# A change to a kernel

A Trainium2 kernel in Tile. Each change is traced through the code before it is run; then its result is given, and at the end why.

## The inputs

From the reference program:

~~~python
D_MODEL = 1024
BATCH = 1
SEQ = 1024
DEPTH = 1
DEC_BATCH = 8
DEC_SEQ = 1
PAST_LEN = 2048
PAGE_SIZE = 128
HEAD_DIM = 64
HEADS_PER_GROUP = 4
DIL_GROUPS = ((128, 1), (512, 4), (2048, 16))
N_HEADS_A = HEADS_PER_GROUP * len(DIL_GROUPS)
D_ATTN = N_HEADS_A * HEAD_DIM
D_GMLP = 512
GMLP_GROUPS = 4
GMLP_GROUP_DIM = D_GMLP // GMLP_GROUPS
CHUNK = 128
D_FF = 2816
N_ADA = 9
EPS = 1e-6
IN_SPLITS = (D_ATTN, 2 * D_ATTN, 3 * D_ATTN, 3 * D_ATTN + D_GMLP, 3 * D_ATTN + 2 * D_GMLP,
             3 * D_ATTN + 2 * D_GMLP + D_MODEL)
D_IN = 3 * D_ATTN + 2 * D_GMLP + 2 * D_MODEL
kernel_name = "hybrid_dilated_attn_gmlp_macaron_decode"
_first_inputs = setup_inputs
_narrow_inputs = setup_inputs
~~~

The reference program's inputs, by name, type and shape:

~~~text
x_prompt: float32 [1, 1024, 1024]
x_sample: float32 [8, 1, 1024]
c_prompt: float32 [1, 1024]
c_sample: float32 [8, 1024]
cache_kv_g0: float32 [1, 8, 128, 2, 4, 64]
cache_kv_g1: float32 [1, 8, 512, 2, 4, 64]
cache_kv_g2: float32 [1, 8, 2048, 2, 4, 64]
ada_w: float32 [1, 1024, 9216]
ada_b: float32 [1, 9216]
norm_g: float32 [1, 3, 1024]
ffn1_up: float32 [1, 1024, 5632]
ffn1_down: float32 [1, 2816, 1024]
w_in: float32 [1, 1024, 5376]
w_branch_a: float32 [1, 768, 1024]
w_branch_b: float32 [1, 512, 1024]
w_out: float32 [1, 1024, 1024]
v_ln_g: float32 [1, 512]
v_ln_b: float32 [1, 512]
w_spatial: float32 [1, 4, 128, 128]
b_spatial: float32 [1, 4, 128]
ffn2_up: float32 [1, 1024, 5632]
ffn2_down: float32 [1, 2816, 1024]
final_g: float32 [1024]
~~~

## The kernel

This version passes the check below. Parts that the changes do not touch are left out, as marked.

~~~python
from collections import deque
from contextlib import ExitStack
import numpy as np
import concourse.bass as bass
from concourse import mybir
from concourse._compat import with_exitstack
FT = mybir.dt.float32
FR = mybir.dt.float32r
AF = mybir.ActivationFunctionType
ALU = mybir.AluOpType
AX = mybir.AxisListType
D = 1024
# ... lines 13 to 15 left out
NT = NP + NS
# ... lines 17 to 19 left out
QW = 258
PW = 516
# ... lines 22 to 24 left out
COL = dict(q=0, k=768, v=1536, u=2304, vb=2816, ga=3328, gb=4352)
# ... lines 26 to 34 left out
    same = (i[None, :] // 64) == (i[:, None] // 64)
# ... lines 36 to 43 left out
class Wt:
    def __init__(self, hi, lo, wc):
        self.hi, self.lo, self.wc = hi, lo, wc
    def at(self, k, j):
        o = k * self.wc + j * 128
        return self.hi[:, o:o + 128], self.lo[:, o:o + 128]
@with_exitstack
def trunk(ctx: ExitStack, tc, a, o):
    nc = tc.nc
    P = 128
    PSUM = bass.MemoryType.PSUM
    mm_f = nc.tensor.matmul
    cpool = ctx.enter_context(tc.tile_pool(name="c", bufs=1))
    qp = ctx.enter_context(tc.tile_pool(name="q", bufs=16))
    rawp = ctx.enter_context(tc.tile_pool(name="raw", bufs=2))
    hip = ctx.enter_context(tc.tile_pool(name="hi", bufs=4))
    lop = ctx.enter_context(tc.tile_pool(name="lo", bufs=4))
    tp = ctx.enter_context(tc.tile_pool(name="t", bufs=7))
    sp = ctx.enter_context(tc.tile_pool(name="s", bufs=4))
    dp = ctx.enter_context(tc.tile_pool(name="d", bufs=1, space=bass.MemoryType.DRAM))
# ... lines 64 to 69 left out
    def qb(dt=FT, name="qb"):
        return qp.tile([P, 2064], dt, tag="q", name=nm(name))
    def four(t):
        return t.rearrange("p (k t) -> p k t", k=4)
    def rows2(t):
        return t.rearrange("p (k t) -> p k t", k=2)
    def tt(dt=FT):
        return tp.tile([P, PW], dt, tag="t", name=nm("t"))
    def two(t):
        return t[:, :PW].rearrange("p (q t) -> p q t", q=2)
    def ends(t, n=4):
        return t.rearrange("p k (q t) -> p k q t", q=2)[:, :, :, 256:]
    def small(n=8):
        return sp.tile([P, 8], FT, tag="s8", name=nm("s"), bufs=6)[:, :n]
    PSB = psp.tile([P, 8, 512], FT, name="PSB")
# ... lines 85 to 91 left out
        q.rotate(-1)
        return PSB[:, i:i + 2, :] if use == "two" else PSB[:, i, :]
    def ps_pt():
        return bank("pt")
    def ps_pv():
        return bank("pv")
    def ps_ms():
        return bank("ms")
# ... lines 100 to 106 stand in the diff
    dealing(**START)
    hi_q, lo_q, smp_q, ada_q = deque(), deque(), deque(), deque()
    pace = [2, 4]
    clock = [0]
    def step(q):
        while q:
            try:
                next(q[0])
# ... lines 115 to 118 left out
    def tick():
        beat[0] += 1
        for g in list(hi_q):
            try:
                next(g)
            except StopIteration:
                hi_q.remove(g)
        if beat[0] % pace[0] == 0:
            step(lo_q)
        if beat[0] % pace[1] == 1:
            step(smp_q)
        step(ada_q)
# ... lines 131 to 134 left out
    for g in range(3):
        n = (LS[g] - 1) * 512
        for b in range(NS):
# ... lines 138 to 143 left out
            for i in range(parts):
                w = rows // parts
                copies.append((t[i * w:(i + 1) * w], s[i * w:(i + 1) * w]))
    def pump_copy():
        if copies:
            t, s = copies.popleft()
            nc.sync.dma_start(t, s)
    slabs, ops = [], []
    def add_slab(src, nk, cols, nw):
        ids = []
        for j in range(nw):
            ids.append(len(ops))
# ... lines 156 to 162 stand in the diff
    marks = deque()
    def open_stretch():
        st["upto"], st["last"] = marks.popleft()
        fill_loads()
    def fill_loads():
        while st["load"] < min(st["upto"], st["free"] + 2):
            i = st["load"]
            sl = slabs[i]
            raw = rawp.tile([P, 2048], FT, tag="raw", name=nm("raw"))
            nc.sync.dma_start(raw[:, :sl["nk"] * sl["cols"]].rearrange("p (k c) -> p k c", k=sl["nk"]), sl["src"])
            raws[i] = raw
            born[i] = clock[0]
            st["load"] += 1
    def advance():
        i, s = ops[st["op"]]
        sl = slabs[i]
        raw = raws[i]
# ... lines 180 to 182 left out
        hi = hip.tile([P, 1024], FR, tag="hi", name=nm("hi"))
        lo = lop.tile([P, 1024], FR, tag="lo", name=nm("lo"))
        v = raw[:, :nk * cols].rearrange("p (k c) -> p k c", k=nk)[:, :, s * wc:(s + 1) * wc]
        h3 = hi[:, :n].rearrange("p (k c) -> p k c", k=nk)
        l3 = lo[:, :n].rearrange("p (k c) -> p k c", k=nk)
        nc.scalar.activation(h3, v, AF.Copy)
        nc.vector.tensor_tensor(l3, v, h3.bitcast(FT), op=ALU.subtract)
        wts_[st["op"]] = Wt(hi, lo, wc)
        st["op"] += 1
        sl["left"] -= 1
        if not sl["left"]:
            del raws[i]
            st["free"] += 1
            fill_loads()
    def pump():
# ... lines 198 to 204 stand in the diff
        while st["op"] <= i:
            advance()
        return wts_[i]
    def mm_chunk(w, j, K, act, c):
        ps = bank("mm")[:, :QW]
        wt = get_wt(w)
        for k in range(K):
            wh, wl = wt.at(k, j)
# ... lines 213 to 216 left out
            if k in (2, 5) and k < K - 1:
                tick()
        return ps
    def mm_pair(w, j, K, act, p, qs=(0, 1)):
        ps = bank("two")[:, :, :QW]
        wt = get_wt(w)
        for k in range(K):
            wh, wl = wt.at(k, j)
            ah, al = act(k, p)
            for q in qs:
                h, l = ah[:, q * QW:(q + 1) * QW], al[:, q * QW:(q + 1) * QW]
                mm_f(ps[:, q, :], wh, h, start=(k == 0), stop=False)
                mm_f(ps[:, q, :], wh, l, start=False, stop=False)
                mm_f(ps[:, q, :], wl, h, start=False, stop=(k == K - 1))
# ... lines 231 to 247 stand in the diff
        nc.sync.dma_start(t, ada_w[:, half * 4:half * 4 + 4, grp * 512:(grp + 1) * 512])
        return t
    ada0, xin, XT = {}, {}, {}
    def load_ada0(grp, *halves):
        for half in halves or (0, 1):
            ada0[grp, half] = ada_load(grp, half)
    def load_x(t):
        if t % 2 == 0:
            xin[t // 2] = rows2(qb(name="xin"))
# ... lines 257 to 273 stand in the diff
    nc.vector.memset(nhalf, -0.5)
    MOD = cpool.tile([P, 72, 9], FT, name="MOD")
    ph = cpool.tile([P, 2048], FT, name="ph")
    RT = ph[:, 512:616]
    STT = cpool.tile([P, 3, 8, 2, 4], FT, name="STT")
    SST = cpool.tile([P, 3, 2, 2], FT, name="SST")
    QSG = [cpool.tile([P, 2, 3, 8], FT, name=f"QSG{i}") for i in range(3)]
    XS = cpool.tile([P, 8, 8], FT, name="XS")
    def rest(n):
        for _ in range(n):
            yield
    scf = ph[:, 256:512].rearrange("p (k t) -> p k t", k=8)
# ... lines 286 to 289 left out
    def ada_stream():
        todo = [(g, h) for g in range(4, 18) for h in range(2)]
        got = {n: ada_load(*todo[n]) for n in range(2)}
        yield from rest(10)
        for n, (grp, half) in enumerate(todo):
            r = got.pop(n)
# ... lines 296 to 301 left out
            if half == 1:
                hi_q.append(ada_fin(grp))
            yield from rest(15)
    def ada_fin(grp):
        ps = ada_ps.pop(grp)
        e = tt()
        nc.scalar.activation(e[:, :512], ps, AF.Copy)
# ... lines 309 to 317 left out
        nc.vector.tensor_reduce(mv, qv[:, :, :9], axis=AX.X, op=ALU.add)
        nc.vector.tensor_tensor(mv, mv, RT[:, n0:n0 + 4, None].to_broadcast([P, 4, 9]), op=ALU.add)
        m = grp // 2
        if m % 3 == 1:
            g0 = 72 + (m // 3) * 8 + (grp % 2) * 4
            nc.vector.scalar_tensor_tensor(mv, mv, 1.0, RT[:, g0:g0 + 4, None].to_broadcast([P, 4, 9]),
                                           op0=ALU.add, op1=ALU.mult)
        elif m % 3 == 2:
            f = 0.5 if m == 5 else 0.25
            nc.vector.tensor_scalar(mv, mv, f, None, op0=ALU.mult)
# ... lines 328 to 333 left out
    def silu_c():
# ... lines 335 to 340 left out
        nc.vector.memset(ph[:, 256:512], 0.0)
        qv = q[:, :128].rearrange("p (k t) -> p k t", k=8)[:, :, :9]
        th = tt()
        t3 = th[:, :72].rearrange("p (k t) -> p k t", k=8)
        nc.scalar.activation(t3, qv, AF.Tanh, scale=0.5)
        nc.vector.scalar_tensor_tensor(t3, t3, 1.0, qv, op0=ALU.add, op1=ALU.mult)
        nc.vector.tensor_scalar(scf[:, :, :9], t3, 0.5, None, op0=ALU.mult)
    def row_stat(row, w, ss, n):
        for h in range(2):
            e = tt()
            v = row[:, h * 512:(h + 1) * 512]
            if h:
                nc.vector.scalar_tensor_tensor(e[:w, :512], v, 1.0, v, op0=ALU.mult, op1=ALU.mult,
# ... lines 354 to 356 left out
    def row_rstd(ss, w, i, n):
        r = R0[:w, i:i + n]
        nc.vector.tensor_tensor(r, ss[:w, :n], ss[:w, 4:4 + n], op=ALU.add)
        nc.vector.tensor_scalar(r, r, 1.0 / D, EPS, op0=ALU.mult, op1=ALU.add)
        nc.gpsimd.tensor_tensor(r, r, nhalf[:w, :n], op=ALU.pow)
    BLOCKS = [(0, 128), (128, 128), (QW, 128), (QW + 128, 128), (256, 2), (QW + 256, 2)]
    accp = {}
    def stat_add(row, k, key, place, alone=False):
        if k == 0:
            accp[key] = [place]
            nc.scalar.activation(place, row, AF.Square)
            return
        s = tt()[:, :row.shape[-1]]
        nc.scalar.activation(s, row, AF.Square)
        if alone:
            accp[key].append(s)
# ... lines 373 to 379 stand in the diff
        ms = ps_ms()
        s, r = small(), small()
        for i, (b, w) in enumerate(blks):
            for n, t in enumerate(parts):
                mm_f(ms[:w, i:i + 1], t[:, b:b + w], ones, start=(n == 0), stop=(n == len(parts) - 1))
        full = sum(w == 128 for b, w in blks)
        for i0, i1, w in ((0, full, 128), (full, len(blks), 2)):
            nc.vector.tensor_scalar(s[:w, i0:i1], ms[:w, i0:i1], 1.0 / D, EPS, op0=ALU.mult, op1=ALU.add)
            nc.gpsimd.tensor_tensor(r[:w, i0:i1], s[:w, i0:i1], nhalf[:w, :i1 - i0], op=ALU.pow)
        yield from rest(then)
        return [r[:w, i:i + 1] for i, (b, w) in enumerate(blks)]
    waiting = set()
    def require(p):
        while any(w[1] == p for w in waiting):
            for g in list(hi_q):
# ... lines 395 to 449 stand in the diff
        for v, (b, w) in zip(rs, BLOCKS):
            mm_f(PSB[:, b0 + b // QW, b % QW:b % QW + w], v.to_broadcast([w, 128]), ident[:w, :w], start=True, stop=True)
        pb = PSB[:, b0:b0 + 2, :QW]
        sh, gp = 24 * i, 24 * i + 8
        ts = tt()[:, :32].rearrange("p (k q t) -> p k q t", k=8, q=2)
        for h in range(2):
            u = ts[:, 4 * h:4 * h + 4]
            mod = lambda n: MOD[:, n + 4 * h:n + 4 * h + 4, 1 + 4 * p:5 + 4 * p].rearrange("p k (q t) -> p k q t", q=2)
            nc.vector.tensor_tensor(u, ends(x[h]), pb[:, None, :, 256:].to_broadcast([P, 4, 2, 2]), op=ALU.mult)
            nc.vector.tensor_tensor(u, u, mod(gp), op=ALU.mult)
            nc.vector.tensor_tensor(u, u, mod(sh), op=ALU.add)
            for k in range(4 * h, 4 * h + 4):
                v = x[h][:, k % 4]
                nc.vector.scalar_tensor_tensor(two(v), two(v), MOD[:, gp + k, 0:1], pb, op0=ALU.mult, op1=ALU.mult)
# ... lines 464 to 466 left out
        yield from (blend if blocks else split_rows)(p, slow)
    def push_norm(i, p, b0, blocks):
        waiting.add((i, p))
        def go():
            yield from pair_norm(i, p, b0, blocks, 1 if p == 0 else 0)
            waiting.discard((i, p))
        hi_q.append(go())
    def keep_x(p, dst):
        for h in range(2):
            nc.sync.dma_start(dst[:, 4 * h:4 * h + 4, p * PW:(p + 1) * PW], XT[p][h])
    class Up:
        ACC = (0, 1, 0, 2, 0, 2, 1)
        AHEAD = 6
        def __init__(self, w, dst):
# ... lines 481 to 483 left out
            self.n, self.next = 7 * NF, 0
            self.raw, self.wt, self.tmp = {}, {}, {}
        def load(self, n):
            if n < NF:
                r = rawp.tile([P, 2048], FT, tag="raw", name=nm("raw"))
                for h in range(2):
                    nc.sync.dma_start(r[:, h * 1024:(h + 1) * 1024].rearrange("p (k c) -> p k c", k=8),
                                      self.w[:, :, h * DFF + n * 128:h * DFF + (n + 1) * 128])
                self.raw[n] = r
        def take(self, s):
            if s >= self.n:
                return
# ... lines 496 to 502 stand in the diff
                f(a1, b1, a1, op=ALU.subtract)
            elif j == 3:
                f(a2, a2, a1, op=ALU.subtract)
                f(a1, b2, a1, op=ALU.subtract)
            self.wt[s] = w, src
        def split(self, s):
            if 0 <= s < self.n:
                w, src = self.wt[s]
                nc.scalar.activation(w[:, :512], src, AF.Copy)
                nc.vector.tensor_tensor(w[:, 512:], src, w[:, :512].bitcast(FT), op=ALU.subtract)
        def prepare(self, s):
            while self.next <= s:
                self.split(self.next - 1)
                self.take(self.next)
                self.next += 1
        def product(self, i, j, halves_):
            w, _ = self.wt[7 * i + j]
            if 1 in halves_:
                del self.wt[7 * i + j]
            go = dict(skip_group_check=True)
            for p in halves_:
                out = PSB[:, 2 * self.ACC[j] + p, :QW]
                for kk in range(4):
                    wh, wl = w[:, kk * 128:(kk + 1) * 128], w[:, 512 + kk * 128:512 + (kk + 1) * 128]
                    h = OPS[p][j]
                    ah, al = h[:, kk * QW:(kk + 1) * QW], h[:, 1032 + kk * QW:1032 + (kk + 1) * QW]
# ... lines 529 to 531 left out
                    if kk % 2:
                        tick()
        def finish(self, i, j, pairs):
            both = len(pairs) == 2
            acc = lambda x: PSB[:, 2 * x:2 * x + 2, :QW] if both else PSB[:, 2 * x + pairs[0], :QW]
            new = lambda: two(tt()) if both else tt()[:, :QW]
# ... lines 538 to 541 left out
            def gate(v):
                u = new()
                nc.scalar.activation(u, v, AF.Tanh, scale=0.5)
                nc.vector.scalar_tensor_tensor(u, u, 1.0, v, op0=ALU.add, op1=ALU.mult)
                return u
            if j == 0:
                t["a"] = new()
                nc.scalar.activation(t["a"], acc(0), AF.Copy)
            elif j == 1:
                nc.vector.tensor_tensor(t["a"], t["a"], acc(1), op=ALU.add)
                t["u"] = gate(t.pop("a"))
            elif j == 2:
                t["b"] = new()
                nc.scalar.activation(t["b"], acc(0), AF.Copy)
            elif j == 3:
                t["c"] = new()
                nc.scalar.activation(t["c"], acc(2), AF.Copy)
            elif j == 4:
                t["d"] = new()
                nc.scalar.activation(t["d"], acc(0), AF.Copy)
                nc.vector.tensor_tensor(t["c"], t["c"], acc(0), op=ALU.add)
# ... lines 563 to 575 stand in the diff
                for j in range(7):
                    self.prepare(min(7 * i + j + self.AHEAD, self.n if n else 7))
                    if j == 2 and n != 1:
                        self.load(i + 2)
                    if n < 2 and j == 0:
                        require(pairs[0])
                    self.product(i, j, pairs)
                    self.finish(i, j, pairs)
                    hook(n, j)
    class Down:
        FIRST = [sum(PARTS[:i]) for i in range(len(PARTS))]
        def __init__(self, wd, src, res, gate, samples):
# ... lines 588 to 590 left out
            for i0, n in zip(self.FIRST, PARTS):
                if n == 4:
                    s = add_slab(wd[:, i0:i0 + 4, :512], 4, 512, 2) + add_slab(wd[:, i0:i0 + 4, 512:], 4, 512, 2)
                    self.plan.append([(s[m // 2], m % 2) for m in range(8)])
                else:
                    s = add_slab(wd[:, i0:i0 + n, :], n, 1024, 2)
                    self.plan.append([(s[m // 4], m % 4) for m in range(8)])
        def rows(self, tiles, i):
            if PARTS[i] == 4:
                return [four(t) for t in tiles]
# ... lines 601 to 604 left out
        def load(self, i):
            if i < len(PARTS):
                self.raw[i] = self.rows([qb(name="g") for _ in range(self.count(i))], i)
                for p in range(2):
                    nc.gpsimd.dma_start(self.raw[i][p], self.src[:, self.FIRST[i]:self.FIRST[i] + PARTS[i],
                                                                 p * PW:(p + 1) * PW])
        def split(self, i, wait):
            yield from rest(wait)
            self.hl[i] = [self.rows([qb(FR, "g") for _ in range(self.count(i))], i) for _ in range(2)]
            raw = self.raw.pop(i)
            for p in range(2):
                for k in range(0, PARTS[i], 2):
                    hi, lo = (self.hl[i][z][p][:, k:k + 2] for z in range(2))
                    v = raw[p][:, k:k + 2]
                    nc.scalar.activation(hi, v, AF.Copy)
                    yield
                    nc.vector.tensor_tensor(lo, v, hi.bitcast(FT), op=ALU.subtract)
                    yield
        def hook(self, n, j, turns):
            if n == turns - 2 and j == 2:
                self.load(0)
            if n < turns - 1:
                return
            if j == 0:
                for _ in self.split(0, 0):
                    pass
            elif j == 1:
                open_stretch()
                self.load(1)
            elif j == 2:
                for p in range(2):
                    XT[p] = [four(qb(name="x")) for h in range(2)]
                for h in range(2):
                    for p in range(2):
                        src, x = self.res[:, 4 * h:4 * h + 4, p * PW:(p + 1) * PW], XT[p][h]
# ... lines 640 to 642 left out
                        for q in range(2):
                            nc.gpsimd.dma_start(x[:, :, q * QW:q * QW + 256], src[:, :, q * QW:q * QW + 256])
# ... lines 645 to 648 left out
            elif j == 5:
                self.load(2)
                advance()
        def job(self, i, m, p, qs, then):
            w, j = self.plan[i][m]
            act = lambda k, p: tuple(self.hl[i][z][p][:, k] for z in range(2))
            def f():
                ps = mm_pair(w, j, PARTS[i], act, p, qs)[:, qs[0]:qs[-1] + 1]
                x = two(XT[p][m // 4][:, m % 4])[:, qs[0]:qs[-1] + 1]
                g = self.gate + m
                nc.vector.scalar_tensor_tensor(x[:, :, :256], ps[:, :, :256], MOD[:, g, 0:1], x[:, :, :256],
                                               op0=ALU.mult, op1=ALU.add)
# ... lines 661 to 664 left out
                nc.vector.tensor_tensor(s, ps[:, :, 256:], mod, op=ALU.mult)
                nc.vector.tensor_tensor(x[:, :, 256:], s, x[:, :, 256:], op=ALU.add)
                then(m, p, qs)
            return [w], f
        def run(self, then, final):
            dealing(**LOWER)
            ahead = None
            for i in range(len(PARTS)):
                if ahead in hi_q:
                    hi_q.remove(ahead)
                    for _ in ahead:
# ... lines 676 to 679 left out
                ahead = self.split(i + 1, 6 if i == 0 else 0)
                hi_q.append(ahead)
                if i:
                    self.load(i + 2)
                run([self.job(i, m, p, (0, 1), lambda *_: None) for n in range(0, 8, 2) for p in range(2) for m in (n, n + 1)])
    g_d = dp.tile([P, NF, NT], FT, name="g_d")
    xs_d = dp.tile([P, 8, NT], FT, name="xs_d")
    x2_d = dp.tile([P, 8, NT], FT, name="x2_d")
    up1, down1 = Up(a["ffn1_up"], g_d), Down(a["ffn1_down"], g_d, xs_d, 16, XS)
    win = a["w_in"][0].rearrange("(k p) c -> p k c", p=128)
    def in_slab(col, n=1):
        return add_slab(win[:, :, col:col + 128 * n], 8, 128 * n, n)
    p_qkv = []
    for s in range(6):
        p_qkv.append([in_slab(COL[x] + s * 128)[0] for x in ("v", "k", "q")])
    p_ga = sum((in_slab(COL["ga"] + i * 128, 2) for i in range(0, 8, 2)), [])
    p_gb = sum((in_slab(COL["gb"] + i * 128, 2) for i in range(0, 4, 2)), [])
    p_vb = in_slab(COL["vb"], 2) + in_slab(COL["vb"] + 256, 2)
    p_u = in_slab(COL["u"], 2) + in_slab(COL["u"] + 256, 2)
    p_gb += sum((in_slab(COL["gb"] + i * 128, 2) for i in range(4, 8, 2)), [])
    wbb = a["w_branch_b"][0].rearrange("(k p) c -> p k c", p=128)
    p_bb = []
    for m in range(0, 8, 4):
        w = add_slab(wbb[:, :, m * 128:m * 128 + 512], 4, 512, 2)
        p_bb += [(w[0], 0), (w[0], 1), (w[1], 0), (w[1], 1)]
# ... lines 705 to 711 stand in the diff
    load_ada0(0, 1)
# ... lines 713 to 723 stand in the diff
    def raw_x(t):
        row = xin[t // 2][:, t % 2, :1024]
        c0 = PW * (t // 4) + BLOCKS[t % 4][0]
        for h in range(2):
            q = bank("tr")
# ... lines 729 to 747 stand in the diff
            nc.tensor.transpose(q[:, k * 8:(k + 1) * 8], srow[:, k * 128:(k + 1) * 128], ident[:8, :8])
        nc.vector.tensor_copy(XS, q[:, :64].rearrange("p (k t) -> p k t", k=8))
        ss = small()
        row_stat(srow, 8, ss, 0)
        row_rstd(ss, 8, 8, 1)
        e = tt()
        nc.vector.tensor_scalar(e[:8, 64:72], ident[:8, :8], R0[:8, 8:9], None, op0=ALU.mult)
        q = ps_pt()
        for k in range(8):
            mm_f(q[:, k * 8:(k + 1) * 8], srow[:, k * 128:(k + 1) * 128], e[:8, 64:72], start=True, stop=True)
        SXT[0] = v = e[:, :64].rearrange("p (k t) -> p k t", k=8)
        nc.vector.tensor_copy(v, q[:, :64].rearrange("p (k t) -> p k t", k=8))
    def sample_norm(h):
        v = SXT[0][:, 4 * h:4 * h + 4]
        nc.vector.tensor_tensor(v, v, MOD[:, 8 + 4 * h:12 + 4 * h, 1:9], op=ALU.mult)
        for p in range(2):
            c = 4 * p
            nc.vector.tensor_tensor(ends(XT[p][h]), v[:, :, c:c + 4].rearrange("p k (q t) -> p k q t", q=2),
                                    MOD[:, 4 * h:4 * h + 4, 1 + c:5 + c].rearrange("p k (q t) -> p k q t", q=2), op=ALU.add)
    def scaled(p, k):
        q = bank("nx")
        for n in range(4):
            mm_f(q[:, n * 128:(n + 1) * 128], xin[2 * p + n // 2][:, n % 2, k * 128:(k + 1) * 128],
                 DG[p][:, n * 128:(n + 1) * 128], start=True, stop=True)
        return q
    def modulate(p, k, q):
        nc.scalar.activation(two(XT[p][k // 4][:, k % 4])[:, :, :256], q.rearrange("p (q t) -> p q t", q=2), AF.Identity,
                             bias=MOD[:, k, 0:1], scale=MOD[:, 8 + k, 0:1])
    def steps(g, n=99):
        for _ in range(n):
            if next(g, 0) == 0:
                return
    silu_c()
    mods = {g: first_mods(g) for g in range(4)}
    fins = {g: ada_fin(g) for g in range(4)}
    steps(mods[0])
# ... lines 784 to 792 stand in the diff
    steps(fins[2])
# ... lines 794 to 806 stand in the diff
    for k in range(4, 8):
# ... lines 808 to 822 stand in the diff
    hi_q.append(second_half())
    waiting.add((0, 1))
    def hook1(n, j):
        if n == len(up1.turns) - 2 and j == 0:
            drain(ada_q)
            while hi_q:
                tick()
            nc.vector.tensor_copy(R0[:, :8], RT[:, 96:104])
# ... lines 831 to 834 left out
    def last1(m, p, qs):
        stat_pair(XT[p][m // 4][:, m % 4], m, p)
        if m == 7:
            keep_x(p, xs_d)
# ... lines 839 to 841 left out
    sg_d = dp.tile([P, 8, NT], FT, name="sg_d")
    sb_d = dp.tile([P, 8, NT], FT, name="sb_d")
    tb_d = dp.tile([P, 8, NT], FT, name="tb_d")
    def plain(k, c):
        t = PLAIN[c // 2][2 * (k // 4) + c % 2]
        o_ = k % 4 * QW
        return t[:, o_:o_ + QW], t[:, 1032 + o_:1032 + o_ + QW]
    def in_jobs(ws, evac, outer=False):
        def job(i, c):
            def f():
                require(c // 2)
                evac(i, c, mm_chunk(ws[i], 0, 8, plain, c))
            return [ws[i]], f
        n = range(len(ws))
# ... lines 856 to 858 left out
    def gate_out(m0, dst):
        held = {}
        def evac(i, c, ps):
            p, q = divmod(c, 2)
            if q == 0:
                held[i] = tt()
            nc.scalar.activation(held[i][:, q * QW:(q + 1) * QW], ps, AF.Tanh, scale=0.5)
            if q == 1:
                nc.gpsimd.dma_start(dst[:, m0 + i, p * PW:(p + 1) * PW], held.pop(i))
        return evac
    QK, AT = {}, []
    QB = ph[:, :512].rearrange("p (j b c) -> p j b c", j=2, b=8)
    def perm(v, g, c0, c1):
        d = DIL[g]
        if d == 1:
            return v[:, c0:c1]
        return v.rearrange("p (r a) -> p a r", r=d)[:, c0 // d:c1 // d, :]
    def qkv_evac(g, j, u):
        s = 2 * g + j
        def evac(i, c, ps):
# ... lines 879 to 883 left out
            row = QK["v"][:, j, :1024] if u == 2 else QK[s][:, u, :1024]
            dst = perm(row, g, c * 256, c * 256 + 256)
# ... lines 886 to 890 left out
            else:
                nc.scalar.activation(dst, src, AF.Copy)
            nc.scalar.activation(QSG[g][:, j, u, 2 * c:2 * c + 2], ps[:, 256:], AF.Copy)
# ... lines 894 to 908 left out
    def attend(g, j):
        s = 2 * g + j
        if not AT:
            AT.extend(rows2(qb(name="at")) for _ in range(3))
        VT = QK["t"][:, j, :1024].rearrange("p (b c) -> p b c", b=8)
        q_, k_, v_ = QK[s][:, 0], QK[s][:, 1], QK["v"][:, j]
        for hf in range(2):
# ... lines 916 to 919 left out
            nc.scalar.activation(VT[:, hf * 4:hf * 4 + 4, :], q.rearrange("p (b c) -> p b c", b=4), AF.Copy)
# ... lines 921 to 924 left out
        for bl in kb:
# ... lines 926 to 930 left out
            nc.scalar.activation(e[:, :n], q[:, :n], AF.Copy)
# ... lines 932 to 942 left out
        def score(n):
# ... lines 944 to 946 left out
            for h in range(2):
                S = ps_sc()
                hs = slice(64 * h, 64 * h + 64)
                for u in range(2):
                    i, lo = i0 + u, los[u]
                    mm_f(S[:, u * 256 + lo:(u + 1) * 256], q_[hs, i * 128:(i + 1) * 128],
                         k_[hs, i * 128 - 128 + lo:(i + 1) * 128], start=True, stop=True)
                e = tt()
                es.append(e)
                e3 = e[:, :512].rearrange("p (u k) -> p u k", u=2)
                S3 = S.rearrange("p (u k) -> p u k", u=2)
                if los[0] == los[1]:
                    lo = los[0]
                    mk = cst[:, C_M2:C_M2 + 128] if g == 2 else cst[:, C_MP + lo:C_MP + 256]
                    nc.vector.tensor_tensor(e3[:, :, lo:], S3[:, :, lo:], mk[:, None, :].to_broadcast([P, 2, 256 - lo]),
                                            op=ALU.add)
                    nc.vector.tensor_reduce(STT[:, g, i0:i0 + 2, 0, 2 * j + h], e3[:, :, lo:], axis=AX.X, op=ALU.max)
# ... lines 964 to 1219 left out
    def gmlp():
# ... lines 1221 to 1223 left out
        for t in range(8):
# ... lines 1225 to 1235 left out
            if t == 3:
# ... lines 1237 to 1240 left out
                nc.vector.scalar_tensor_tensor(wsT, tri, 0.0, q.rearrange("p (g i) -> p g i", g=4),
                                               op0=ALU.is_equal, op1=ALU.mult)
# ... lines 1243 to 1246 left out
            yield from rest(3)
# ... lines 1248 to 1258 left out
        for t in range(8):
# ... lines 1260 to 1268 left out
            nc.vector.tensor_tensor(e[:, :512], mx, bs, op=ALU.add)
            nc.vector.tensor_tensor(u, e3, u, op=ALU.mult)
            if t == 3:
# ... lines 1272 to 1275 left out
                nc.vector.tensor_tensor(s3, q3, w00[:, :, None].to_broadcast([P, 4, 8]), op=ALU.mult)
                b0 = bs.rearrange("p (g i) -> p g i", g=4)[:, :, 0:1].to_broadcast([P, 4, 8])
                nc.vector.tensor_tensor(s3, s3, b0, op=ALU.add)
            yield from rest(2)
        for p in range(2):
            sv = s3[:, :, 4 * p:4 * p + 4].rearrange("p f (q t) -> p f q t", q=2)
            nc.vector.tensor_tensor(ends(U[p]), sv, ends(U[p]), op=ALU.mult)
    def copy_to(dst, flag):
        def evac(i, c, ps):
            nc.scalar.activation(dst[c // 2][:, i, c % 2 * QW:(c % 2 + 1) * QW], ps, AF.Copy)
# ... lines 1286 to 1288 left out
    lo_q.append(gmlp())
    run(in_jobs(p_vb, copy_to(V, v_done), True))
    run(in_jobs(p_u, copy_to(U, u_done), True))
    GM, AS = {}, {}
    def split_g(p):
        GM[p] = [four(qb(FR, "gm")) for _ in range(2)]
        hi, lo = GM[p]
        for k in range(0, 4, 2):
            src = U[p][:, k:k + 2]
            nc.scalar.activation(hi[:, k:k + 2], src, AF.Copy)
            nc.vector.tensor_tensor(lo[:, k:k + 2], src, hi[:, k:k + 2].bitcast(FT), op=ALU.subtract)
            yield
    def split_a():
        for s in range(6):
            g, j = divmod(s, 2)
            for p in range(2):
                if j == 0:
                    AS[p, g] = qb(FR, "as").rearrange("p (z j t) -> p z j t", z=2, j=2)
                hi, lo = (two(AS[p, g][:, z, j]) for z in range(2))
                for o_, n, d0, d1 in ((p * 512, 512, 0, 256), (NP + 4 * p, 4, 256, QW)):
                    src = AT[g][:, j, o_:o_ + n].rearrange("p (q t) -> p q t", q=2)
                    nc.scalar.activation(hi[:, :, d0:d1], src, AF.Copy)
                    nc.vector.tensor_tensor(lo[:, :, d0:d1], src, hi[:, :, d0:d1].bitcast(FT), op=ALU.subtract)
                yield
                yield
    def now(g, *args):
        return [([], lambda: hi_q.append(g(*args)))]
    ld = {}
    def fetch(key, d, m, p):
        ld[key] = [tt() for _ in d]
        for t, s in zip(ld[key], d):
            nc.gpsimd.dma_start(t, s[:, m, p * PW:(p + 1) * PW])
# ... lines 1321 to 1327 left out
    def bb_job(n):
# ... lines 1329 to 1331 left out
        def f():
# ... lines 1333 to 1336 left out
            t, = ld.pop(("b", n))
            nc.vector.scalar_tensor_tensor(two(t), two(t), 1.0, pb, op0=ALU.add, op1=ALU.mult)
            nc.sync.dma_start(tb_d[:, m, p * PW:(p + 1) * PW], t)
        return [wb], f
    jobs = in_jobs(p_gb[4:], gate_out(4, sb_d), True)
    run(jobs[:8] + [([], lambda: drain(lo_q))] + now(split_g, 0) + now(split_g, 1) + jobs[8:]
        + [([], lambda: [fetch_bb(0), fetch_bb(1)])])
    while hi_q:
        tick()
    dealing(**PAIRS)
    hi_q.append(split_a())
    run([bb_job(n) for n in range(16)])
    pace[:] = 2, 4
    while hi_q:
        tick()
    act_a = lambda k, p: tuple(AS[p, k // 2][:, z, k % 2] for z in range(2))
    M = {}
    def merged(k, p):
        return tuple(four(t)[:, k % 4] for t in M[p, k // 4])
    def ba_job(n):
        m, p = divmod(n, 2)
        def f():
            fetch_ba(n + 1)
            ps = mm_pair(p_ba[m], 0, 6, act_a, p)
            x1, x2 = ld.pop(("a", n))
            nc.vector.scalar_tensor_tensor(two(x1), two(x1), 1.0, ps, op0=ALU.add, op1=ALU.mult)
            nc.vector.tensor_tensor(x1, x1, x2, op=ALU.add)
            if m % 4 == 0:
                M[p, m // 4] = qb(FR, "m"), qb(FR, "m")
            hi, lo = merged(m, p)
            nc.scalar.activation(hi, x1, AF.Copy)
            nc.vector.tensor_tensor(lo, x1, hi.bitcast(FT), op=ALU.subtract)
# ... lines 1369 to 1386 stand in the diff
                                           op0=ALU.mult, op1=ALU.add)
            s = small(4).rearrange("p (q t) -> p q t", q=2)
# ... lines 1389 to 1396 stand in the diff
                up2.load(0)
# ... lines 1398 to 1406 stand in the diff
    run([out_job(n) for n in range(16)])
    dealing(**UPPER)
    fgc = R0[:, :8]
    fgb = ph[:, :1024]
    def hook2(n, j):
        if n == 5 and j == 0:
            nc.gpsimd.dma_start(fgb, bcast(a["final_g"], 1024))
        down2.hook(n, j, len(up2.turns))
        if n >= 4 and j == 2:
            pump_copy()
    up2.run(hook2)
    SPOT = {(0, 0): (1024, 1540), (1, 0): (1540, 1798), (1, 1): (1024, 1282)}
    def last2(m, p, qs):
        key = p, qs[0]
        last = key == (1, 1)
        c0, c1 = qs[0] * QW, (qs[-1] + 1) * QW
        x = XT[p][m // 4][:, m % 4, c0:c1]
        stat_add(x, m, key, ph[:, slice(*SPOT[key])], last and m == 7)
        if last and m < 4:
            v = x[:, :256]
            nc.scalar.activation(v, v, AF.Copy, scale=fgc[:, m:m + 1])
        if m == 7:
            hi_q.append(finish_last() if last else finish(p, qs))
    def turned(p, b, w, hf, q):
        for k in range(4):
            nc.tensor.transpose(q[:w, k * 128:(k + 1) * 128], XT[p][hf][:, k, b:b + w], ident)
        return q
    def scaled(row, w, hf, q, r):
        f4 = lambda v: v.rearrange("p (f c) -> p f c", f=4)
        nc.vector.scalar_tensor_tensor(f4(row[:w, hf * 512:(hf + 1) * 512]), f4(q[:w, :]), r,
                                       f4(fgb[:w, hf * 512:(hf + 1) * 512]), op0=ALU.mult, op1=ALU.mult)
    def out_rows(p, b, w):
        q, t = divmod(b, QW)
# ... lines 1440 to 1443 left out
    def shifted(blks, q0):
        return [(b - q0 * QW, w) for b, w in blks]
    def finish(p, qs):
        blks = [v for v in BLOCKS if v[0] // QW in qs]
        rs = yield from rstd((p, qs[0]), shifted(blks, qs[0]), 5, 3)
        for (b, w), r in zip(blks, rs):
            row = rows2(qb(name="y"))[:, 0, :1024]
            for hf in range(2):
                scaled(row, w, hf, turned(p, b, w, hf, ps_pt() if hf else ps_pv()), r)
                yield
            nc.sync.dma_start(out_rows(p, b, w), row[:w])
    def finish_last():
        blks = [v for v in BLOCKS if v[0] // QW == 1]
# ... lines 1457 to 1459 left out
        rs = yield from rstd((1, 1), shifted(blks, 1), 0, 0)
# ... lines 1461 to 1465 left out
        rows_ = [rows2(qb(name="y"))[:, 0, :1024] for _ in blks]
        for n, (b, w) in enumerate(blks[:2]):
            nc.scalar.activation(rows_[n][:, :512], banks[n, 0], AF.Copy, scale=rs[n])
            scaled(rows_[n], w, 1, banks[n, 1], rs[n])
            nc.sync.dma_start(out_rows(1, b, w), rows_[n])
        for hf in range(2):
            scaled(rows_[2], w2, hf, banks[2, hf], rs[2])
# ... lines 1473 to 1478 left out
_INS = ['x_prompt', 'x_sample', 'c_prompt', 'c_sample', 'cache_kv_g0', 'cache_kv_g1', 'cache_kv_g2', 'ada_w', 'ada_b',
# ... lines 1480 to 1483 left out
def build(shapes):
# ... lines 1485 to 1487 left out
    a = {n: nc.dram_tensor(f"in_{n}_dram", s, FT, kind="ExternalInput").ap() for n, s in shapes.items()}
    o = [nc.dram_tensor(f"out_{i}_dram", s, FT, kind="ExternalOutput").ap() for i, s in enumerate(_OUTS)]
# ... lines 1490 to 1492 left out
def kernel(**inputs):
    from concourse.bass_utils import run_bass_kernel_spmd as _run
# ... lines 1495 to 1499 left out
~~~

## The check

Each version is built for the chip and then run in the instruction-level simulator with its race detector on. The run must end, and the outputs must be finite and agree with the reference within bounds. A version can fail by a data race, a semaphore race, a deadlock, NaN or inf, wrong values, a read of memory that it has not written, or a refusal by the build. The simulator fills memory that was never written with NaN and refuses most reads of bytes that still belong to an earlier tile. Tile gives a tile its slot at its first write; tiles of one tag take their slots in the order in which the code first writes them, while other ready work may be reordered; a deadlock over slots is found when the kernel is built.

## Change 1, to the kernel above

~~~diff
--- before.py
+++ after.py
@@ -100,7 +100,7 @@
     def ps_sc():
         return bank("sc")
     START = dict(sc=(2, 4), pt=(7,), ms=(7,), tr=(0, 7), nx=(1, 3, 5, 6))
-    UPPER = dict(sc=(6,), pt=(7,), ms=(3,), nx=(1, 3, 5, 6))
+    UPPER = dict(sc=(6,), pt=(7,), ms=(3,), nx=(1, 3, 5, 6), tr=(6, 7))
     LOWER = dict(two=(2, 4, 0), pt=(7,), pv=(6,), ms=(7,))
     MIDDLE = dict(mm=(0, 1, 2), sc=(3, 4), pt=(5,), pv=(6,), ms=(7,))
     PAIRS = dict(two=(0, 2), ms=(7,))
@@ -156,7 +156,7 @@
             ops.append((len(slabs), j))
         slabs.append(dict(src=src, nk=nk, cols=cols, nw=nw, left=nw))
         return ids
-    st = dict(load=0, free=0, op=0, dead=0, upto=0, last=0)
+    st = dict(load=0, free=0, op=0, done=0, upto=0, last=0)
     raws, born, wts_ = {}, {}, {}
     def stretch():
         marks.append((len(slabs), len(ops)))
@@ -198,7 +198,7 @@
         if st["op"] >= st["last"]:
             return
         i, s = ops[st["op"]]
-        if i not in raws or clock[0] - born[i] < 2 or st["op"] - st["dead"] >= 4:
+        if i not in raws or clock[0] - born[i] < 2 or st["op"] - st["done"] >= 4:
             return
         advance()
     def get_wt(i):
@@ -231,17 +231,14 @@
             if k < K - 1 and (len(qs) == 2 or k % 2):
                 tick()
         return ps
-    def after(rest):
-        if rest:
-            st["dead"] = max(st["dead"], min(rest))
-        clock[0] += 1
-        pump()
-        tick()
     def run(jobs):
         for n, (ws, f) in enumerate(jobs):
             f()
             if ws:
-                after([w for m in jobs[n + 1:] for w in m[0]] or [max(ws) + 1])
+                st["done"] += sum(all(w not in m[0] for m in jobs[n + 1:]) for w in ws)
+                clock[0] += 1
+                pump()
+                tick()
     ada_w = a["ada_w"][0].rearrange("(k p) c -> p k c", p=128)
     def ada_load(grp, half):
         t = qb(name="ada")[:, :2048].rearrange("p (k c) -> p k c", k=4)
@@ -257,17 +254,17 @@
         nc.sync.dma_start(xin[t // 2][:, t % 2, :1024], a["x_prompt"][0, t * 128:(t + 1) * 128, :])
     cs_rows = rows2(qb(name="cs"))
     crow, srow = cs_rows[:9, 0, :1024], cs_rows[:8, 1, :1024]
-    load_ada0(0, 0)
     nc.scalar.dma_start(crow[0:1], a["c_prompt"])
     nc.sync.dma_start(crow[1:9], a["c_sample"])
     cst = cpool.tile([P, C_END], FT, name="cst")
     nc.sync.dma_start(cst[:, :C_M0], a["consts"][:, :C_M0])
     ident = cst[:, C_ID:C_ID + 128]
-    nc.scalar.dma_start(srow, a["x_sample"].rearrange("b t d -> (b t) d"))
     rows = tt()
     nc.scalar.dma_start(rows[0:72, :128], a["ada_b"].rearrange("l (n p) -> (l n) p", p=128))
     nc.scalar.dma_start(rows[72:96, :128], a["norm_g"].rearrange("l i (n p) -> (l i n) p", p=128))
     nc.scalar.dma_start(rows[96:104, :128], a["final_g"].rearrange("(n p) -> n p", p=128))
+    load_ada0(0, 0)
+    nc.scalar.dma_start(srow, a["x_sample"].rearrange("b t d -> (b t) d"))
     mis = cpool.tile([P, 24], FT, name="mis")
     R0, ones, nhalf, w00 = mis[:, 0:9], mis[:, 9:10], mis[:, 10:14], mis[:, 14:18]
     nc.vector.memset(ones, 1.0)
@@ -373,7 +370,7 @@
         else:
             nc.gpsimd.tensor_tensor(accp[key][0], accp[key][0], s, op=ALU.add)
     def stat_pair(row, k, p):
-        stat_add(row, k, p, ph[:, 1024:1540] if p == 0 else ph[:, :PW])
+        stat_add(row, k, p, ph[:, 1024:1540] if p == 0 else ph[:, :PW], k == 7)
     def rstd(key, blks, wait, then):
         parts = accp.pop(key)
         yield from rest(wait)
@@ -395,55 +392,67 @@
                 if next(g, 0) == 0:
                     hi_q.remove(g)
     OPS, PLAIN = {}, {}
-    def halves(t):
+    def high(t):
         w = qb(FR, "h")
-        hi, lo = (four(w[:, z:z + 1032]) for z in (0, 1032))
-        nc.scalar.activation(hi, t, AF.Copy)
-        nc.vector.tensor_tensor(lo, t, hi.bitcast(FT), op=ALU.subtract)
+        nc.scalar.activation(four(w[:, :1032]), t, AF.Copy)
         return w
+    def low(w, t):
+        nc.vector.tensor_tensor(four(w[:, 1032:]), t, four(w[:, :1032]).bitcast(FT), op=ALU.subtract)
     def split_rows(p, slow):
-        x = XT[p]
         PLAIN[p] = []
+        last = None
         for h in range(2):
             for q in range(2):
-                PLAIN[p].append(halves(x[h][:, :, q * QW:(q + 1) * QW]))
+                t = XT[p][h][:, :, q * QW:(q + 1) * QW]
+                w = high(t)
+                PLAIN[p].append(w)
+                if last:
+                    low(*last)
+                last = w, t
                 yield from rest(1 + slow)
+        low(*last)
     def blend(p, slow):
         x = XT[p]
         B = [[x[h][:, :, q * QW:(q + 1) * QW] for q in range(2)] for h in range(2)]
         H = OPS[p] = [None] * 7
-        pool, dve = nc.gpsimd.tensor_tensor, nc.vector.tensor_tensor
+        dve = nc.vector.tensor_tensor
         t3 = [tt().rearrange("p (k t) -> p k t", k=2) for _ in range(2)]
+        gap = 2 if slow else 1
+        H[0] = high(B[0][0])
+        H[1] = high(B[1][0])
+        low(H[0], B[0][0])
+        yield from rest(gap)
+        low(H[1], B[1][0])
+        yield from rest(gap)
         for z in range(2):
-            (pool if slow else dve)(t3[z], B[1][1][:, 2 * z:2 * z + 2], B[0][1][:, 2 * z:2 * z + 2], op=ALU.subtract)
-        pool(B[0][1], B[0][1], B[0][0], op=ALU.subtract)
-        H[0] = halves(B[0][0])
-        yield from rest(1 + slow)
-        H[1] = halves(B[1][0])
-        yield from rest(1 + slow)
-        if slow:
-            H[6] = halves(B[1][1])
-            yield from rest(2 * slow)
+            dve(t3[z], B[1][1][:, 2 * z:2 * z + 2], B[0][1][:, 2 * z:2 * z + 2], op=ALU.subtract)
+        H[6] = high(B[1][1])
+        yield from rest(gap)
+        dve(B[0][1], B[0][1], B[0][0], op=ALU.subtract)
+        yield from rest(gap)
         for z in range(2):
             v = B[0][0][:, 2 * z:2 * z + 2]
-            (pool if slow else dve)(v, v, t3[z], op=ALU.add)
-        if slow:
-            yield from rest(3 * slow)
-        H[2] = halves(B[0][0])
-        yield from rest(1 + slow)
+            dve(v, v, t3[z], op=ALU.add)
+        H[2] = high(B[0][0])
+        yield from rest(gap)
         w = H[3] = qb(FR, "h")
+        part = lambda o_, z: w[:, o_ + z * PW:o_ + z * PW + PW].rearrange("p (k t) -> p k t", k=2)
         for z in range(2):
-            hi, lo = (w[:, o_ + z * PW:o_ + z * PW + PW].rearrange("p (k t) -> p k t", k=2) for o_ in (0, 1032))
-            nc.scalar.activation(hi, t3[z], AF.Copy)
-            dve(lo, t3[z], hi.bitcast(FT), op=ALU.subtract)
-        yield from rest(1 + slow)
-        H[4] = halves(B[0][1])
-        yield from rest(1 + slow)
+            nc.scalar.activation(part(0, z), t3[z], AF.Copy)
+        low(H[2], B[0][0])
+        yield from rest(gap)
+        for z in range(2):
+            dve(part(1032, z), t3[z], part(0, z).bitcast(FT), op=ALU.subtract)
+        H[4] = high(B[0][1])
+        yield from rest(gap)
         dve(B[1][0], B[1][0], B[0][0], op=ALU.subtract)
-        H[5] = halves(B[1][0])
-        yield from rest(1 + slow)
-        if not slow:
-            H[6] = halves(B[1][1])
+        H[5] = high(B[1][0])
+        yield from rest(gap)
+        low(H[4], B[0][1])
+        yield from rest(gap)
+        low(H[5], B[1][0])
+        yield from rest(gap)
+        low(H[6], B[1][1])
     def pair_norm(i, p, b0, blocks, slow):
         x = XT[p]
         rs = yield from rstd(p, BLOCKS, 5, 3)
@@ -496,7 +505,7 @@
             n, j = divmod(s, 7)
             a1, a2, b1, b2 = (self.raw[n][:, q * 512:(q + 1) * 512] for q in range(4))
             w = hip.tile([P, 1024], FR, tag="hi", name=nm("hi")) if s % 2 else lop.tile([P, 1024], FR, tag="lo", name=nm("lo"))
-            f = nc.gpsimd.tensor_tensor
+            f = nc.vector.tensor_tensor
             src = (a1, a2, a1, a1, b1, b2, a2)[j]
             if j == 2:
                 f(b1, b1, b2, op=ALU.add)
@@ -563,13 +572,13 @@
             elif j == 5:
                 nc.vector.tensor_tensor(t["b"], t["b"], acc(2), op=ALU.add)
                 u = t.pop("u")
-                nc.gpsimd.tensor_tensor(u, u, t.pop("b"), op=ALU.mult)
+                nc.vector.tensor_tensor(u, u, t.pop("b"), op=ALU.mult)
                 store(u, 0)
             else:
                 v = t.pop("d")
                 nc.vector.tensor_tensor(v, v, acc(1), op=ALU.add)
                 u = gate(v)
-                nc.gpsimd.tensor_tensor(u, u, t.pop("c"), op=ALU.mult)
+                nc.vector.tensor_tensor(u, u, t.pop("c"), op=ALU.mult)
                 store(u, 1)
         def run(self, hook):
             for n, (i, pairs) in enumerate(self.turns):
@@ -705,7 +714,10 @@
     wba = a["w_branch_a"][0].rearrange("(k p) c -> p k c", p=128)
     p_ba = sum((add_slab(wba[:, :, i * 128:i * 128 + 256], 6, 256, 2) for i in range(0, 8, 2)), [])
     wo = a["w_out"][0].rearrange("(k p) c -> p k c", p=128)
-    p_wo = [sum((add_slab(wo[:, :, h * 256:h * 256 + 256], 8, 256, 2) for h in range(4)), []) for _ in range(2)]
+    wo_slab = lambda h: add_slab(wo[:, :, h * 256:h * 256 + 256], 8, 256, 2)
+    p_wo = [sum((wo_slab(h) for h in range(4)), [])]
+    p_wo.append([wo_slab(1), wo_slab(0)])
+    p_wo[1] = p_wo[1][1] + p_wo[1][0] + p_wo[0][4:]
     stretch()
     up2, down2 = Up(a["ffn2_up"], g_d), Down(a["ffn2_down"], g_d, x2_d, 64, None)
     stretch()
@@ -713,11 +725,11 @@
     for t in range(4):
         load_x(t)
     load_ada0(2)
-    for t in range(4, 8):
-        load_x(t)
     up1.load(0)
     for grp in (1, 3):
         load_ada0(grp)
+    for t in range(4, 8):
+        load_x(t)
     up1.load(1)
     nc.sync.dma_start(cst[:, C_M0:], a["consts"][:, C_M0:])
     SXT, DG = {}, {}
@@ -729,19 +741,22 @@
             for k in range(4):
                 nc.tensor.transpose(q[:, k * 128:(k + 1) * 128], row[:, (h * 4 + k) * 128:(h * 4 + k + 1) * 128], ident)
             e = tt()[:, :512]
-            if h:
+            if h and t < 4:
                 nc.vector.tensor_copy(e, q)
             else:
                 nc.scalar.activation(e, q, AF.Copy)
-            nc.sync.dma_start(xs_d[:, 4 * h:4 * h + 4, c0:c0 + 128], e.rearrange("p (k t) -> p k t", k=4))
+            nc.gpsimd.dma_start(xs_d[:, 4 * h:4 * h + 4, c0:c0 + 128], e.rearrange("p (k t) -> p k t", k=4))
     def row_scales(p):
         ss = small()
         for n in range(4):
             row_stat(xin[2 * p + n // 2][:, n % 2, :1024], 128, ss, n)
+            if n % 2:
+                yield
         row_rstd(ss, 128, 4 * p, 4)
         DG[p] = tt()
         for n in range(4):
             nc.vector.tensor_scalar(DG[p][:, n * 128:(n + 1) * 128], ident, R0[:, 4 * p + n:4 * p + n + 1], None, op0=ALU.mult)
+        yield
     def sample_rows():
         q = ps_pt()
         for k in range(8):
@@ -784,9 +799,7 @@
     steps(fins[0], 1)
     sample_rows()
     steps(fins[0])
-    row_scales(0)
-    for t in range(4):
-        raw_x(t)
+    steps(row_scales(0))
     XT[0], XT[1] = ([four(qb(name="x")) for h in range(2)] for p in range(2))
     got = [scaled(0, k) for k in range(4)]
     steps(mods[2])
@@ -794,13 +807,10 @@
     for k in range(4):
         modulate(0, k, got[k])
     sample_norm(0)
-    row_scales(1)
-    for t in range(4, 8):
-        raw_x(t)
-    for k in range(4):
-        modulate(1, k, scaled(1, k))
     got = [scaled(0, k) for k in range(4, 8)]
     up1.prepare(1)
+    for t in range(4):
+        raw_x(t)
     for grp in (1, 3):
         steps(mods[grp])
         steps(fins[grp])
@@ -808,15 +818,21 @@
         modulate(0, k, got[k - 4])
     sample_norm(1)
     def second_half():
-        for k in range(4, 8):
+        yield from row_scales(1)
+        for k in range(8):
             modulate(1, k, scaled(1, k))
             yield
-        yield from blend(1, 0)
+        b = blend(1, 0)
+        for t in range(4, 8):
+            next(b)
+            raw_x(t)
+            yield
+        yield from b
         waiting.discard((0, 1))
         ada_q.append(ada_stream())
     b = blend(0, 0)
     for s in range(2, up1.AHEAD):
-        steps(b, 1)
+        steps(b, 2)
         up1.prepare(s)
     steps(b)
     dealing(**UPPER)
@@ -1369,18 +1385,18 @@
         return [p_ba[m]], f
     run([ba_job(n) for n in range(16)])
     xl = {}
+    pm = [(0, m) for m in range(8)] + [(1, m) for m in range(7, -1, -1)]
     def xold(n):
         if n < 16:
-            p, m = divmod(n, 8)
+            p, m = pm[n]
             xl[n] = tt()
             nc.gpsimd.dma_start(xl[n], xs_d[:, m, p * PW:(p + 1) * PW])
-    ahead = [0]
     def out_job(n):
-        p, m = divmod(n, 8)
+        p, m = pm[n]
         def f():
             xold(n + 2)
             ps = mm_pair(p_wo[p][m], 0, 8, merged, p)
-            if m == 0:
+            if n % 8 == 0:
                 XT[p] = [four(qb(name="x")) for h in range(2)]
             x, old = XT[p][m // 4][:, m % 4], two(xl.pop(n))
             nc.vector.scalar_tensor_tensor(two(x)[:, :, :256], ps[:, :, :256], MOD[:, 40 + m, 0:1], old[:, :, :256],
@@ -1389,8 +1405,8 @@
             mod = MOD[:, 40 + m, 1 + 4 * p:5 + 4 * p].rearrange("p (q t) -> p q t", q=2)
             nc.vector.tensor_tensor(s, ps[:, :, 256:], mod, op=ALU.mult)
             nc.vector.tensor_tensor(two(x)[:, :, 256:], s, old[:, :, 256:], op=ALU.add)
-            stat_pair(x, m, p)
-            if m == 7:
+            stat_pair(x, n % 8, p)
+            if n % 8 == 7:
                 keep_x(p, x2_d)
                 push_norm(2, p, 4 if p == 0 else 6, True)
             if n == 11:
@@ -1398,9 +1414,7 @@
             elif n == 13:
                 up2.load(1)
             if n >= 13:
-                for _ in range(2):
-                    up2.prepare(ahead[0])
-                    ahead[0] += 1
+                up2.prepare(2 * n - 25)
         return [p_wo[p][m]], f
     xold(0)
     xold(1)
~~~

### Trace

1. Hunks in order.
- `UPPER` gains `tr=(6, 7)`.
- `st["dead"]` becomes `st["done"]`, used in `pump` and `run`; `after` goes.
- Start-up loads are reordered: `load_ada0(0, 0)` and `srow` later, `load_x(4..7)` later.
- `stat_pair` passes `alone` at k == 7, which holds one `t` tile.
- `halves` splits into `high` and `low`, rewriting `split_rows` and `blend` (tag `q`, `t3` in tag `t`).
- `Up.take` and the two gated products move from gpsimd to vector.
- `p_wo[1]` shrinks to two new slabs plus `p_wo[0][4:]`.
- `raw_x` stores from gpsimd; its copy engine depends on t; `row_scales` becomes a generator.
- `raw_x(4..7)`, `row_scales(1)` and all of `modulate(1, k)` move into `second_half`.
- `out_job` walks m from 7 to 0 for p = 1; `prepare(2 * n - 25)`.

2. `tr=(6, 7)`. Does `raw_x` in `second_half` overwrite an open bank? Turn 0 accumulates in `2 * self.ACC[j] + p`; for p = 0 these are banks 0, 2, 4. `nx` uses 1, 3, 5, 6. `raw_x` fills bank 6 or 7 and copies it to `e` with no yield between, and `modulate(1, k, scaled(1, k))` also consumes its bank before yielding. `ada_stream`, which could hold an `sc` bank across yields, is appended only after `yield from b`. No held bank is touched. In START, four `scaled(0, k)` results sit in 1, 3, 5, 6 while `raw_x(0..3)` uses 0 and 7: disjoint.

3. Does `done` count each weight once? A weight is added at the job after which it is in no later `m[0]`. Every printed run keeps a weight's uses in one job list (`out_job` 0..15, each Down part, `bb_job` 0..15). The runs in lines 964 to 1219 are left out, so they are not judged.

4. `p_wo` indices. Relative ops: slabs 0..3 give 0..7; `wo_slab(1)` gives 8, 9 (m 2, 3); `wo_slab(0)` gives 10, 11 (m 0, 1). `p_wo[1][1] + p_wo[1][0] + p_wo[0][4:]` = [10, 11, 8, 9, 4, 5, 6, 7]. Index m gives the columns of m each time.

5. Slots of `hi`/`lo` (4 each). After n = 3, done = 4 and ops 4..7 may be live; through n = 7 `op - done` = 4 stops the pump. n = 8 (m 7) ends op 7, done = 5, op 8 is advanced. n = 9 ends 6, advances 9; n = 10 ends 5, advances 10; n = 11 ends 4, advances 11. Never more than four live. Release is out of order (7 before 4), but slots come from whichever tiles are released, so tile 8 need not await tile 4. n = 12 uses 9, n = 13 uses 8, n = 14 uses 11, n = 15 uses 10.

6. `up2` shares these tags. n = 13 runs `prepare(1)`: s 0 in `lo`, s 1 in `hi`; ops 10, 11 live, so three of four. n = 14: s 2, 3, with op 10 live: 1 + 2. n = 15: s 4, 5, three in each after op 10's last matmul. The sequence 1, 3, 5 equals the old pairs 0-1, 2-3, 4-5. `raw` (2 slots): slab 4 is finished when op 9 is advanced after n = 9, before `up2.load(0)` at n = 11; slab 5 after n = 11, before `load(1)` at n = 13.

7. Does `blend` change a source between `high` and its `low`? B00: high, low, then `v + t3`. B10: high and low before `dve(B[1][0], ...)`. t3 is B11 - B01 before B01 changes; B01 subtracts the original B00 before the add. H2's low precedes any further write of B00 (there is none). H3's low uses unchanged t3. H4's low follows a B01 that stays fixed, H5's follows a fixed B10, and B11 is never written. Values equal the old ones. H3 fills 0..1032 and 1032..2064 in two 516 parts each; `low` writes `w[:, 1032:]`, 1032 wide. All bytes are covered.

8. `split_rows` delays each low by one, and `low(*last)` ends it before `waiting.discard`, which `require` awaits.

9. Tag `q`, 16 slots. Loads at start: cs 1, ada 8, xin 4 = 13. When XT[0][0] and XT[1][0] are first written, cs and groups 0, 2 are finished: 4 + 4 + 2 = 10. At blend(0): XT 4, xin 2, H 7 = 13. In `second_half`: XT[1] 2, xin2 and xin3, OPS[0] 7 = 11; first `next(b)` adds two: 13; the third adds H6 with xin2 finished after `raw_x(5)`: 13. xin3 ends at `raw_x(7)`, then H2..H5: 7 + 7 + 2 = 16. It fits exactly. Only afterwards does `ada_stream` load, when XT[1] is free.

10. `q` in the output projection: at n ≥ 8, M[1] 4, XT 4, H of p = 0 7: 15. After n = 15, 14 + XT[1] 2 = 16. Fits.

11. Tag `t`, 7 slots. In turn 0, `finish` holds at most u, b, c, d; `t3` adds 2, `raw_x`'s `e` adds 1: 7. DG[1] is last read by `scaled(1, 7)` before t3 is first written. Others drain through already issued work, so no cycle. In the output projection: `xl` 3, the square 1, and either the held square 1 or t3 2: at most 6. In up2's first turn the held square (read by the matmuls of `rstd`) ends before t3 of p = 1 starts.

12. The held square: is the sum complete? `rstd` loops `for n, t in enumerate(parts)` with `start=(n == 0)` and stop on the last, each column's group closed before the next opens. Two parts, both 516 wide, and BLOCKS end at 516. For p = 1 reversed, `stat_pair(x, n % 8, p)` gives k = 0 first and 7 last, so `place` is seeded.

13. XT[1] ends are written by `sample_norm(0)` and `(1)` before the first 256 columns of each q; `modulate` writes only `[:, :, :256]`. Both are there before `blend(1, 0)`. The MOD groups 0..3 are finished by then. `scaled` is rebound later for the final rows, but `require` at the second turn drains `second_half` long before that definition. `next(b)` four times cannot exhaust a generator of over ten yields. `steps(row_scales(0))` sees None, not 0, and runs on to the end.

14. Engines: vector takes SBUF inputs in take and the products, all legal; gpsimd stores SBUF to DRAM without a cast. In `raw_x`, gpsimd does not read PSUM; scalar or vector does, as the Trainium skill's PSUM page requires. The stores of xs_d come before the Down hook's reads of `self.res`, a tracked tile. Moved loads: `rows` and `srow` keep writers ahead of their readers; `ones` and `nhalf` follow unchanged.

15. Weighing: no fault found. The riskiest places are the `q` tag at exactly 16 tiles in `second_half`, closed by `raw_x(7)` standing before `yield from b`, and the out-of-order release of ops 7..4, closed by `op - done >= 4` together with free-slot allocation. The forecast is a pass, with remaining doubt in the unseen runs and the tight slot counts.

Verdict before the run: it passes the check (chance of passing: 82 in 100).

### Result

The version passed the check. It also gave the right result on a Trainium2 chip.

## Why change 1 passed

A near version deadlocked:

~~~text
DeadlockException: Deadlock detected!
Tile h89_637 (needed by I-638, InstActivation from kernel.py::397) is waiting for a slot of tag 'q' of pool 'q' (bufs=16); all of that tag's slots are held by h52_389, h53_391, h55_402, h57_412, h58_414, h60_423, h61_426, h83_595, h84_597, h85_618, h87_629, h88_631, x35_229, x36_230, xin14_133, xin15_136.
If the tiles on a line above must be live at the same time, raise bufs= for their tag or give some of them another tag.
  line 1509, in kernel: nc = build({n: v.shape for n, v in arrays.items()})
  line 1502, in build: with _tile.TileContext(nc) as tc:
~~~

From that version to this one:

~~~diff
--- before.py
+++ after.py
@@ -742,5 +742,5 @@
                 nc.tensor.transpose(q[:, k * 128:(k + 1) * 128], row[:, (h * 4 + k) * 128:(h * 4 + k + 1) * 128], ident)
             e = tt()[:, :512]
-            if h:
+            if h and t < 4:
                 nc.vector.tensor_copy(e, q)
             else:
@@ -823,9 +823,11 @@
             modulate(1, k, scaled(1, k))
             yield
-        yield from blend(1, 0)
+        b = blend(1, 0)
+        for t in range(4, 8):
+            next(b)
+            raw_x(t)
+            yield
+        yield from b
         waiting.discard((0, 1))
-        for t in range(4, 8):
-            yield
-            raw_x(t)
         ada_q.append(ada_stream())
     b = blend(0, 0)
~~~

The tight place is tag `q`, 16 slots, while `second_half` builds the operands of the second half. Seven tiles of `OPS[0]` are still wanted by later products, the two `XT[1]` tiles are being blended, and `blend(1, 0)` writes seven `h` tiles: 7 + 2 + 7 = 16. No slot is left for the two `xin` tiles that `raw_x(4..7)` reads.

The near version ran `yield from blend(1, 0)` before those `raw_x` calls. Its message shows this: seven older `h` tiles, five new ones, x35, x36, xin14 and xin15 make 16, and h89 waits. By the order in `blend`, the five are H0, H1, H6, H2 and H3, and h89 is H4. The last readers of the `xin` tiles stood after H4 in the code, so they could not give up their slots. The rule comes from the message and the written order, which `tc.manual_schedule()` fixes on each engine in this kernel.

Here `next(b)` and `raw_x(t)` alternate four times. The four steps write only H0, H1 and H6. The count is 13 after the first step and 13 again at H6, since `raw_x(5)` has ended one `xin`. After `raw_x(7)` it is 12, and H2 to H5 bring it to 16. The line that keeps it right is `raw_x(t)` inside that loop, before `yield from b`.

The trace in hindsight. The forecast was right. Step 9 decided it: its counts 11, 13, 13 and 16 recount correctly, and it names `raw_x(7)` before the rest of `blend` as the condition. Step 13 is false in "a generator of over ten yields": with `gap` 1, `blend` yields exactly ten times, which still leaves room for four calls of `next(b)`. Step 2 took the pair of turn 0 from `self.turns`, which is left out, and step 3 set aside the unprinted runs. Step 5 assumed that any released slot of a tag can be reused. The pass settles that the build finds no slot deadlock in `q`, `t`, `hi`, `lo` or `raw`, and the chip run gave the right result.

To carry over. When a generator that writes many tiles of one tag is moved near the last readers of older tiles of that tag, count the live tiles at each first write, and check that those last reads come earlier in the code than the write that needs the final slot.
